# A change to a kernel

A Trainium2 kernel in raw Bass. Each change is traced through the code before it is run; then its result is given, and at the end why.

## The inputs

From the reference program:

~~~python
D_MODEL = 1024
BATCH = 1
SEQ = 512
DEPTH = 2
N_MIXERS = 2
N_POOL_LAYERS = (DEPTH + N_MIXERS - 1) // N_MIXERS
N_MLA_LAYERS = DEPTH // N_MIXERS
EXPAND = 2
POOL_WIDTH = EXPAND * D_MODEL
POOL_WINDOWS = (2, 4, 8, 16)
N_POOL_GROUPS = len(POOL_WINDOWS)
POOL_GROUP = POOL_WIDTH // N_POOL_GROUPS
N_HEADS = 16
QK_NOPE_DIM = 128
QK_ROPE_DIM = 64
QK_HEAD_DIM = QK_NOPE_DIM + QK_ROPE_DIM
V_HEAD_DIM = 128
Q_LORA_RANK = 384
KV_LORA_RANK = 256
MLA_WIDTH = N_HEADS * V_HEAD_DIM
MLA_IN_WIDTH = Q_LORA_RANK + KV_LORA_RANK + QK_ROPE_DIM + MLA_WIDTH
ROPE_THETA = 10000.0
Q_BLOCK = 128
EPS = 1e-6
DEPTH_2 = 1
ATT_PATTERNS = ((128, 1), (512, 4), (2048, 16))
ATT_GROUPS = len(ATT_PATTERNS)
ATT_HEADS = 8
ATT_HEAD_DIM = 64
ATT_WIDTH = ATT_HEADS * ATT_HEAD_DIM
ATT_BLOCK = 128
RWKV_WIDTH = D_MODEL
RWKV_HEAD_DIM = 64
RWKV_HEADS = RWKV_WIDTH // RWKV_HEAD_DIM
DECAY_LORA = 64
AAA_LORA = 64
GATE_LORA = 160
D_FF = 2816
CONV_WIDTH = 3
N_BRANCHES = 2
RMS_EPS = 1e-6
def setup_inputs(seed=0):
    out = dict(first_inputs(seed))
    for name, value in second_inputs(seed + 1).items():
        if name != "x":
            out[name + "_2"] = value
    return out
def setup_inputs(seed=0):
    import zlib
    import numpy as np
    out = dict(_drawn_inputs(seed))
    spreads = {}
    factors = {'pool_norm': 3.812,
     'pool_scale': 6.007,
     'mla_norm': 8.0,
     'mla_q_norm': 8.0,
     'mla_kv_norm': 8.0,
     'b_ada_2': 2.833,
     'norm1_w_2': 6.232,
     'b_gate_2': 8.0,
     'w2_2': 173.986,
     'a0_2': 8.0,
     'k_k_2': 200.0,
     'k_a_2': 8.0,
     'lnx_w_2': 200.0,
     'lnx_b_2': 200.0,
     'norm2_w_2': 29.568,
     'conv_b_2': 64.0,
     'w0_2': 7.651,
     'w_att_out_2': 2.76}
    for name, (base, spread) in spreads.items():
        noise = np.random.default_rng([zlib.crc32(name.encode()), seed]).standard_normal(out[name].shape)
        drawn = base * np.exp(spread * noise) if base else spread * noise
        out[name] = __import__('jax').numpy.asarray(drawn.astype(out[name].dtype))
    for name, factor in factors.items():
        out[name] = (out[name] * factor).astype(out[name].dtype)
    return out
~~~

## The kernel

This version passes the check below. Parts that the changes do not touch are left out, as marked.

~~~python
from contextlib import ExitStack, nullcontext
import numpy as np
import concourse.bass as bass
from concourse import mybir
P = 128
S = 512
D = 1024
DT = D // P
EPS = 1e-6
POOL_WINDOWS = (2, 4, 8, 16)
PAD = 16
HEADS = 16
# ... lines 13 to 21 left out
CH = 64
CHUNKS = S // CH
PAIRS = D // P
RWKV_IN = 3 * D + 64 + 64 + 160
GATE0 = ATT_IN + RWKV_IN
GN_EPS = 64e-5
D_FF = 2816
# ... lines 29 to 34 stand in the diff
TWO_PI = (6.28125, 0.00193500518798828125, 3.0199159795074593e-07)
PI_IN = 3.14159250259399414
F32 = mybir.dt.float32
F32R = mybir.dt.float32r
# ... lines 39 to 52 left out
VEC_ALL = sum(r for _, r in VEC_ROWS)
VEC_TILES = -(-VEC_ALL // P)
STREAM = [("pool", 4, 6), ("pool_out", 2, 4), ("lat", 1, 4), ("mz", 1, 2), ("heads", 1, 26), ("mla_out", 2, 2),
          ("att", 3, 6), ("lora", 1, 2), ("rkv", PAIRS, 3), ("mix", 4, 2), ("wo", 2, 2), ("up", 11, 2),
          ("down", 2, 6)]
STRIP0 = {}
for _name, _n, _m in STREAM:
    STRIP0[_name] = sum(n * m for _, n, m in STREAM[:len(STRIP0)])
# ... lines 61 to 112 left out
        before = sum(2 if k % m != 1 else 1 for k in range(n + 1) if (k - n) % 2 == 0)
        return (STRIP0[ph] // 2 + before) * 16
    before = STRIP0[ph] // 2 + j // 2 + 1
# ... lines 116 to 139 left out
LEVELS = (
# ... lines 141 to 167 left out
def build(nc, a, out):
    with ExitStack() as ctx:
        def sb(name, shape, dt=F32, stack=None):
            return (stack or ctx).enter_context(nc.sbuf_tensor(name, shape, dt))
        sems = {}
        def sem(name):
            if name not in sems:
                sems[name] = ctx.enter_context(nc.semaphore(name))
            return sems[name]
        bank = [ctx.enter_context(nc.psum_tensor(f"bank{b}", [P, S], F32)) for b in range(8)]
# ... lines 178 to 188 left out
        sq = sb("sq", [P, 2 * S])
# ... lines 190 to 205 left out
        key_floor, key_rise = spare[:, 12:13], spare[:, 13:14]
# ... lines 207 to 210 left out
        gneps_c = sb("gneps_c", [P, 1])
# ... lines 212 to 214 left out
        def tile(buf, i):
            return buf[:, i * S:(i + 1) * S]
# ... lines 217 to 260 left out
        with ExitStack() as st:
# ... lines 262 to 274 left out
                fac0 = sb("fac0", [P, 32], F32, st2)
                zden = sb("zden", [P, 32], F32, st2)
            with ExitStack() as st2:
                yr = sb("yr", [P, PAIRS * S], F32, st2)
                with ExitStack() as st3:
                    wlow = sb("wlow", [P, S], F32, st3)
                    glow = sb("glow", [P, 2 * S], F32, st3)
                    lw2 = sb("lw2", [P, P], F32, st3)
                    lg2 = sb("lg2", [P, 2 * P], F32, st3)
                    mid = sb("mid", [P, CHUNKS], F32, st3)
                    fade = [sb(f"fade{b}", [P, CHUNKS], F32, st3) for b in range(2)]
                    pcol = [sb(f"pcol{b}", [P, 16], F32, st3) for b in range(3)]
                    aT = [sb(f"aT{b}", [P, S], F32, st3) for b in range(2)]
                    rT = [sb(f"rT{b}", [P, S], F32, st3) for b in range(2)]
                    bonus = [sb(f"bonus{b}", [P, S], F32, st3) for b in range(2)]
                    vT = [sb(f"vT{b}", [P, S], F32, st3) for b in range(2)]
                    vtok = sb("vtok", [P, S], F32, st3)
                    bN = [sb("bN", [P, S], F32, st3), tile(xT, 4)]
                    kN = sb("kN", [P, S], F32, st3)
                    bT = sb("bT", [P, S], F32, st3)
                    kkT = sb("kkT", [P, S], F32, st3)
                    Gak = sb("Gak", [P, S], F32, st3)
                    Gqb = [sb("Gqb", [P, S], F32, st3), tile(xT, 5)]
                    Gqk = sb("Gqk", [P, S], F32, st3)
                    rhs = sb("rhs", [P, CH], F32, st3)
# ... lines 300 to 306 stand in the diff
                    lwd = sb("lwd", [P, S], F32, st3)
                    restart = sb("restart", [P, S], F32, st3)
                    inv_D = sb("inv_D", [P, S], F32, st3)
                    inv_DA = sb("inv_DA", [P, S], F32, st3)
                    inv_U = sb("inv_U", [P, S], F32, st3)
                    inv_E16 = sb("inv_E16", [P, S], F32, st3)
                    inv_E32 = sb("inv_E32", [P, S], F32, st3)
                    glowL = sb("glowL", [P, S], F32R, st3)
                    lw2L = sb("lw2L", [P, P], F32R, st3)
                    lg2L = sb("lg2L", [P, 2 * P], F32R, st3)
                    aa = inv
# ... lines 318 to 320 left out
                    gn_x, gn_y, gn_sq, gn_dev = inv_DA, inv_U, inv_E16, inv_E32
# ... lines 322 to 342 left out
        V, A, G, M = nc.vector, nc.scalar, nc.gpsimd, nc.tensor
        products_done, raw_split = sem("products_done"), sem("raw_split")
        raw_loaded = [sem(f"raw_loaded{b}") for b in range(2)]
        evac = [sem(f"bank_taken{b}") for b in range(4)]
# ... lines 347 to 349 left out
        fill = lambda ph, b: FILL0[ph][b]
        def out_tile_taken(ph, t):
            b = (t // 2 % 2) * 2 + t % 2
            return evac[b], fill(ph, b) + t // 4 + 1
        def lora_loads(p):
            return ((lw2[0:64, :], a["w2_2"][0, :, p * P:(p + 1) * P]),
                    (lw2[64:128, :], a["a2_2"][0, :, p * P:(p + 1) * P]))
        def gate_bank(p):
            return bank[6 if p < PAIRS - 1 else 2]
        def gate_dst(p, j):
# ... lines 360 to 365 stand in the diff
            return (whi3, wlo3) if i % 2 else (whi[1], wlo[1])
        def mix_gate(i, j, half):
            if i % 2 == 0:
                return tile((sq, hf)[j], half)
# ... lines 370 to 386 left out
        LAT = ((0, 256), (256, 256), (512, 128), (640, 64))
# ... lines 388 to 448 left out
        def _(sp):
# ... lines 450 to 455 left out
            for ph, n, m in STREAM:
# ... lines 457 to 464 left out
                def load_strips(i):
                    for j in range(m):
                        s = STRIP0[ph] + i * m + j
                        par = s % 2 if ph == "rkv" else j % 2
# ... lines 469 to 471 left out
                        if src is None:
                            for t in range(2):
                                c0 = (GATE0 if j == 2 else ATT_IN) + t * D + i * P
                                sp.dma_start(dst[:, :, t * P:(t + 1) * P], w_in2[:, :, c0:c0 + P])\
                                    .then_inc(raw_loaded[par], 16)
                            continue
                        sp.dma_start(dst, src).then_inc(raw_loaded[par], 16)
# ... lines 479 to 504 left out
        def _(pool):
# ... lines 506 to 547 left out
            def split_ready(i, j):
                if i == 0 or (i, j) == (1, 1):
                    pool.wait_ge(products_done, done_value(STRIP0["mix"] - 1, 1))
                if i == 1 and j == 1:
                    pool.wait_ge(sem("rk.bon"), PAIRS)
# ... lines 553 to 557 left out
            def split_tile(hi, lo, x, signal):
                G.tensor_scalar(hi, x, 1.0, 1.0, ALU.mult, ALU.mult)
                pool.drain()
                G.tensor_tensor(lo, x, f32(hi), ALU.subtract).then_inc(sem(signal), 1)
# ... lines 562 to 592 left out
            def split_strips(ph, n, m, i):
                    for j in range(m):
                        s = STRIP0[ph] + i * m + j
                        par = s % 2 if ph == "rkv" else j % 2
                        _, K, W = strip_source(ph, i, j)
                        pool.wait_ge(raw_loaded[par], loaded_value(ph, i, j, m))
# ... lines 599 to 614 left out
                        else:
                            mid = first_half(K) * W
                            parts = [[x[:, c] for x in (r, h, l)] for c in (slice(0, mid), slice(mid, K * W))]
                        for r_, h_, l_ in parts:
                            G.tensor_scalar(h_, r_, 1.0, 1.0, ALU.mult, ALU.mult)
                            pool.drain()
                            G.tensor_tensor(l_, r_, f32(h_), ALU.subtract).then_inc(raw_split, 1)
# ... lines 622 to 657 left out
        def act_rms(act, name, width, src=None):
            if src is None:
                act.wait_ge(sem("norm.sum"), NORM0[name]["sum"] + 1)
            A.activation(rms4[:, :], bank[7][:, 0:4] if src is None else src, ACT.Sqrt, scale=1.0 / width, bias=eps_c[:, 0:1]).then_inc(sem("norm.rms"), 1)
# ... lines 662 to 679 left out
            pe.wait_ge(sem("norm.sq"), NORM0[name]["sq"] + n)
# ... lines 681 to 705 left out
        def add_squares(dve, name, d, which=None):
            dve.wait_ge(sem("norm.sq"), NORM0[name]["sq"] + (d if which is None else 2 * d + which) + 1)
            acc, x = (tile(hf, 0) if which else inv[:, :]), tile(sq, d % 2 if which is None else which)
            dve.drain()
            add = V.tensor_tensor(acc, acc, x, ALU.add) if d else V.tensor_copy(acc, x)
            add.then_inc(sem("norm.acc"), 1)
        def dve_inverse(dve, name):
            dve.wait_ge(sem("norm.rms"), NORM0[name]["rms"] + 1)
            V.reciprocal(rinv4[:, :], rms4[:, :]).then_inc(sem("norm.inv"), 1)
# ... lines 715 to 747 left out
        def _(pe):
# ... lines 749 to 765 left out
            def bank_free(ph, b, n):
                if isinstance(n, int) and fill(ph, b) + n == 0:
                    return
                pe.wait_ge(evac[b], fill(ph, b) + n)
# ... lines 770 to 883 left out
            for j in range(2, 4):
                s, par, w = STRIP0["lat"] + j, j % 2, LAT[j][1]
                bank_free("lat", par * 2, 1)
                product(bank[par * 2][0:w, :], par, w, 0, w, h_out, half_at=1, strip=s).then_inc(products_done, 1)
# ... lines 888 to 981 left out
            def attention(i):
                def scores(qb):
                    w = (qb + 1) * P
                    if qb > 0:
                        pe.wait_ge(sem("m.exp"), i * 8 + 2 * qb)
# ... lines 987 to 995 left out
                def turned(u):
                    qb, h = divmod(u, 2)
                    U = i * 8 + u
# ... lines 999 to 1076 left out
            for g in range(3):
# ... lines 1078 to 1090 left out
                def scores(u):
                    U = units_before + u
                    if U >= 4:
                        pe.wait_ge(sem("att.exp"), U - 2)
# ... lines 1095 to 1136 left out
                def values_taken(banks):
                    for b in banks:
                        pe.wait_ge(evac[b], fill("att", b) + 3 * g + 3)
                def turned(u):
                    U = units_before + u
                    pe.wait_ge(sem("att.exp"), U + 1)
# ... lines 1143 to 1206 left out
            def rkv_slice(p, odd, n):
                z, k = divmod(n, DT)
                z = (1, 0, 2)[z]
                s, W, c0 = STRIP0["rkv"] + p * 3 + z // 2, (256, 256, P)[z], z % 2 * P
                slot = (odd + z // 2) % 2
                if k == 0:
                    bank_free("rkv", z, p)
# ... lines 1214 to 1230 left out
            def lora_products(q):
                pe.wait_ge(sem("lw.ld"), (q + 1) * 32)
                if q == 0:
                    pe.wait_ge(sem("lora.act"), 1)
# ... lines 1235 to 1241 stand in the diff
                pe.wait_ge(sem("lw.split"), q + 1)
                pe.wait_ge(sem("wlow.split"), 1)
                for n, (w, x) in enumerate(((lw2H, wlowH), (lw2H, wlowL), (lw2L, wlowH))):
                    for rows, dst in ((slice(0, 64), lora_bank(q)), (slice(64, 128), bank[7])):
                        mm = M.matmul(dst[:, :], w[rows, :], x[rows, :], start=(n == 0), stop=(n == 2))
                mm.then_inc(sem("rk.lora"), 1)
            def key_norms(q):
# ... lines 1249 to 1255 stand in the diff
            def bonus_sums(q):
                pe.wait_ge(sem("rk.bon"), q + 1)
                if q >= 2:
                    pe.wait_ge(sem("gt.taken"), 2 * q + 2)
                M.matmul(bank[6][:, :], same[64][:, :], Rr[:, :], start=True, stop=True)\
                    .then_inc(sem("rk.bs"), 1)
            def variances(p):
                pe.wait_ge(sem("gn.q"), p + 1)
                M.matmul(bank[4][:, :], same[64][:, :], gn_sq[:, :], start=True, stop=True).then_inc(sem("gn.v"), 1)
            def gate(p, bonus_taken):
                pe.wait_ge(sem("lg.ld"), (p + 1) * 64)
                pe.wait_ge(sem("rk.bonus"), bonus_taken)
                pe.wait_ge(sem("rk.y"), p + 1)
                dst = gate_bank(p)
# ... lines 1270 to 1276 left out
            def wide_part(q):
                def rkv(lo, hi):
# ... lines 1279 to 1281 left out
                rkv(0, 2)
                if q >= 2:
                    variances(q - 2)
                rkv(2, 8)
# ... lines 1286 to 1290 left out
                rkv(8, 16)
                if q >= 2:
                    key_norms(q)
                rkv(16, 20)
# ... lines 1295 to 1298 left out
                rkv(20, 24)
                if q == 1:
                    key_norms(1)
            def gates(q):
                pe.wait_ge(evac[0], fill("rkv", 0) + q + 1)
                for n in range(3 * DT):
                    gate_part(q, n)
                pe.wait_ge(sem("rk.bonus"), q)
# ... lines 1307 to 1309 left out
            def mix_part(kind, i, half, k, n):
                K, dst = (4 if kind == "a" else PAIRS), bank[MIX_BANK[kind][i % 2][half]]
                if n == 0 and k == 0:
                    if i >= 2:
                        pe.wait_ge(sem("mx.att_taken" if kind == "a" else "mx.r_taken"), 2 * (i - 2) + half + 1)
                    elif (kind, i, half) == ("r", 0, 1):
# ... lines 1316 to 1321 stand in the diff
                    strip_ready(STRIP0["mix"] + 2 * i + (kind == "r"), int(k > 0))
                if n == 0 and half == 0 and i == 0:
                    if kind == "a":
                        pe.wait_ge(sem("mx.at"), k + 1)
# ... lines 1326 to 1357 left out
            def chunk_products(dst, left, right, lo=0, hi=CHUNKS, start=None):
                for c in range(lo, hi):
                    cs = slice(c * CH, (c + 1) * CH)
                    for rows in HEAD_ROWS:
                        R = right[rows, 0:CH] if right is identity or right is centre else right[rows, cs]
# ... lines 1363 to 1365 left out
            def gram(q, name):
                b, left, right = {"D": (1, bT, aT[q % 2]), "A": (0, aT[q % 2], bT), "ak": (7, kkT, aT[q % 2]),
                                  "qb": (0, bT, rT[q % 2]), "qk": (7, kkT, rT[q % 2])}[name]
                if name == "D":
                    pe.wait_ge(sem("rk.kr"), q + 1)
                    pe.wait_ge(evac[1], fill("rkv", 1) + min(q + 1 + (q == 0), PAIRS))
                elif name == "A":
                    pe.wait_ge(sem("gt.taken"), 2 * q + 2)
                    pe.wait_ge(evac[0], fill("rkv", 0) + min(q + 1 + (q == 0), PAIRS))
                elif name == "ak":
                    pe.wait_ge(sem("rk.sig"), min(q + 1 + (q == 0), PAIRS))
                elif name == "qb":
                    pe.wait_ge(sem("rk.ge"), q * 8 + GRAM_TAKEN["E32"])
                elif name == "qk":
                    pe.wait_ge(sem("rk.te"), q * 3 + 2)
                chunk_products(bank[b], left, right).then_inc(sem("rk.gram"), 1)
            def turn(b, x, signal, by=identity):
                chunk_products(bank[b], x, by).then_inc(sem(signal), 1)
            def level(q, k, w):
                left, right, _ = LEVELS[k][w]
                if k == 0 and w == 0:
                    pe.wait_ge(sem("rk.ge"), q * 8 + GRAM_TAKEN["DA"])
                elif k == 0:
                    pe.wait_ge(sem("rk.bonus"), min(q + (q == 0), PAIRS))
# ... lines 1390 to 1396 left out
                               identity if right == "I" else inv_t[right]).then_inc(sem(f"inv.pe{w}"), 1)
# ... lines 1398 to 1443 left out
            def started(b, left, right, hi=CHUNKS):
                return chunk_products(bank[b], left, right, 0, hi, start=0)
            def chain(p):
                par = p % 2
# ... lines 1448 to 1455 left out
                    else:
                        beside_last_chain(2 * step)
                        beside_last_chain(2 * step + 1)
                pe.wait_ge(sem("rk.ge"), p * 8 + GRAM_TAKEN["qk"])
# ... lines 1460 to 1473 stand in the diff
                    if c > 0:
                        pe.wait_ge(sem("sq.st"), p * (CHUNKS - 1) + c)
                        each_head(bank[2][:, cs], aT[par][:, cs], state, False).then_inc(sem("sq.r"), 1)
                        each_head(bank[3][:, cs], state, rT[par][:, cs], False)
                    between(c * 3)
                    pe.wait_ge(sem("sq.re"), p * CHUNKS + c + 1)
                    each_head(bank[5][:, cs], inverse[par][:, cs], rhs, True).then_inc(sem("sq.sa"), 1)
                    between(c * 3 + 1)
                    pe.wait_ge(sem("sq.se"), p * CHUNKS + c + 1)
                    if c + 1 < CHUNKS:
                        mm = each_head(bank[4][:, cs], bN[par][:, cs], sa, False)
# ... lines 1485 to 1489 left out
                    mm = each_head(bank[3][:, cs], sa, Gqb[par][:, cs], False)
                    if c + 1 == CHUNKS:
# ... lines 1492 to 1502 left out
            pe.wait_ge(evac[0], fill("rkv", 0) + 1)
# ... lines 1504 to 1507 left out
            for step in range(1, 24):
                prepare(0, step)
                for n in range(*GATES_BESIDE.get(step, (0, 0))):
# ... lines 1511 to 1517 stand in the diff
                if p + 2 < PAIRS:
                    wide_part(p + 2)
                    gates(p + 2)
# ... lines 1521 to 1586 left out
            pe.wait_ge(sem("norm.sq"), n0["sq"] + DT)
# ... lines 1588 to 1590 left out
        def _(act):
# ... lines 1592 to 1610 left out
            for g in range(4):
                s0 = STRIP0["pool"] + 6 * g
                for t in range(4):
# ... lines 1614 to 1617 left out
                    A.copy(upad[n % 2][:, PAD:PAD + S], bank[t][:, :]).then_inc(evac[t], 1)
# ... lines 1619 to 1629 left out
            A.activation(tile(ang, 1), tile(ang, 0), ACT.Sin, scale=0.5).then_inc(sem("trig.s"), 1)
            def take_latent(t):
                s, half, b = ((0, 0, 0), (0, 1, 1), (1, 0, 2), (1, 1, 3), (2, 1, 0))[t]
                product_ready(STRIP0["lat"] + s, half)
                A.copy(lat_t[t], bank[b][:, :]).then_inc(evac[b], 1)
# ... lines 1635 to 1638 left out
            A.activation(tile(hf, 0), lat_t[3], ACT.Square).then_inc(sem("norm.sq"), 1)
            take_latent(4)
            act.drain()
            A.activation(tile(hf, 1), lat_t[4], ACT.Square).then_inc(sem("norm.sq"), 1)
# ... lines 1643 to 1657 left out
            def take_queries(i):
                head_products("q", i, 0)
                for h in range(2):
                    b = HEAD_USE[f"q{h}", i][0]
                    A.copy(tile(qT, h), bank[b][:, :]).then_inc(evac[b], 1)
            def take_keys(i):
                head_products("kv", i, 0)
                for h in range(2):
                    b = HEAD_USE[f"k{h}", i][0]
                    A.activation(tile(kT, h), bank[b][:, :], ACT.Copy, scale=QK_SCALE).then_inc(evac[b], 1)
            def take_values(i):
# ... lines 1669 to 1671 left out
                for n, name in enumerate(("va", "vb")):
                    b = HEAD_USE[name, i][0]
                    A.copy(vN[:, n * 512:(n + 1) * 512], bank[b][:, :]).then_inc(evac[b], 1)
            def take_condition(i):
                b = HEAD_USE["ada", i][0]
                act.wait_ge(sem("ada.col"), i + 1)
                A.copy(ada[:, i * 6:(i + 1) * 6], bank[b][:, 0:6]).then_inc(evac[b], 1)
            def upper_part(t):
                act.wait_ge(sem("m.y"), t // 2 * 4 + 4)
                A.copy(y2H[:, t * S:(t + 1) * S], tile(zm, t)).then_inc(sem("m.hi"), 1)
            def attention(i):
                def exponentials(u):
# ... lines 1684 to 1687 left out
                    A.activation(prob[n][:, 0:w], score_bank[u % 2][:, 0:w], ACT.Exp, bias=stat[:, n:n + 1],
                                 accum_out=stat[:, 4 + n:5 + n]).then_inc(sem("m.exp"), 1)
                def take_turned(u):
# ... lines 1691 to 1694 left out
                    A.copy(probT[u % 2][:, 0:w], turn_bank[:, 0:w]).then_inc(sem("m.te"), 1)
# ... lines 1696 to 1764 left out
            for g in range(3):
# ... lines 1766 to 1776 left out
                def exponentials(u):
                    h, blocks = units[u]
                    U = units_before + u
# ... lines 1780 to 1782 left out
                    for qb, kb0, nk, c0 in att_rows(blocks):
                        n = g * 32 + qb * ATT_HEADS + h
                        ex = A.activation(ap_[U % 2][:, c0:c0 + nk * P], bank[score_slot(U)][:, c0:c0 + nk * P],
                                          ACT.Exp, bias=nmax[:, n:n + 1], accum_out=den[:, n:n + 1])
                    ex.then_inc(sem("att.exp"), 1)
                exponentials(0)
                exponentials(1)
                for b in range(4):
                    product_ready(sg + 5, b // 2)
                    A.copy(tile(av, b), bank[b][:, :]).then_inc(evac[b], 1)
                def take_pair(u):
                    h = units[u][0]
                    act.wait_ge(sem("att.pv"), units_before + u + 1)
                    A.copy(tile(num[g], h // 2), bank[7][:, :]).then_inc(sem("att.num"), 1)
# ... lines 1797 to 1804 left out
            act.wait_ge(sem("att.exp"), units_before)
# ... lines 1806 to 1818 left out
            A.activation(fac[:, :], fac[:, :], ACT.Exp).then_inc(sem("st.e"), 1)
# ... lines 1820 to 1830 left out
                    act.dma_start(dst, src).then_inc(sem("lw.ld"), 16)
            def sigmoids(q):
                act.wait_ge(sem("rk.lora"), q + 1)
                if q > 0:
# ... lines 1835 to 1841 stand in the diff
                    act.wait_ge(sem("cmb.pe"), pr)
                for g in range(3):
                    f = (fac0 if g == 0 else fac[:, 32 * g:32 * g + 32])[:, :]
                    f = f.rearrange("p (k h) -> p k h", k=4)[:, :, 2 * pr:2 * pr + 2]
                    A.copy(spread[g][:, :].rearrange("p (k h e) -> p k h e", k=4, h=2),
                           f.unsqueeze(3).to_broadcast([P, 4, 2, 64])).then_inc(sem("cmb.f"), 1)
                if pr == 0:
                    act.wait_ge(evac[2], fill("lora", 2) + 1)
                    A.activation(wlow[0:64, :], wlow[0:64, :], ACT.Tanh).then_inc(sem("lora.act"), 1)
                if pr == 1:
                    for b in (0, 3):
                        act.wait_ge(evac[b], fill("lora", b) + 1)
                    A.activation(tile(glow, 0), tile(glow, 0), ACT.Sigmoid)
                    for r0 in (64, 32):
                        A.activation(glow[r0:r0 + 32, S:2 * S], glow[0:32, S:2 * S], ACT.Sigmoid)
                    A.activation(glow[0:32, S:2 * S], glow[0:32, S:2 * S], ACT.Sigmoid).then_inc(sem("lora.act"), 1)
# ... lines 1858 to 1866 left out
            def load_mix_gates(i):
                act.wait_ge(sem("gt.kept"), 16 * (2 * i + 2))
                if i < 2:
                    act.wait_ge(sem("rk.bon"), PAIRS)
# ... lines 1871 to 1877 left out
            def mix_gates(i):
                act.wait_ge(sem(f"mx.gates{i % 2}"), i // 2 * 64 + 64)
                for j in range(2):
                    for half in range(2):
                        g = mix_gate(i, j, half)
# ... lines 1883 to 1905 stand in the diff
                A.activation(out_[:, :], bank[z][:, :], ACT.Copy, scale=pcol[q % 3][:, 11 + z:12 + z])\
                    .then_inc(sem(f"rk.first{z}"), 1)
            def wide_part(q):
                more = q < PAIRS
# ... lines 1910 to 1918 left out
                if more:
                    act.wait_ge(sem("rk.bon"), q)
                    first_term(q, 1, Kr)
# ... lines 1922 to 1925 left out
                if more:
                    act.wait_ge(sem("rk.bs"), q)
                    first_term(q, 0, Rr)
                    key_lengths(q)
                    act.wait_ge(sem("rk.bonus"), q - 1)
                    act.wait_ge(sem("rk.tv"), q - 1)
                    first_term(q, 2, vT[q % 2])
            def take_gate(q, turn):
# ... lines 1934 to 1940 left out
                A.copy(tile(xT, q % 2 * 2 + j), gate_dst(q, j)[:, :]).then_inc(sem("gt.taken"), 1)
# ... lines 1942 to 1944 left out
            def chain(p):
                def take_right_side(c):
                    act.wait_ge(sem("sq.r"), p * CHUNKS + c + 1)
                    A.copy(rhs[:, :], bank[2][:, c * CH:(c + 1) * CH]).then_inc(sem("sq.re"), 1)
                for c in range(CHUNKS):
                    cs = slice(c * CH, (c + 1) * CH)
                    take_right_side(c)
                    act.wait_ge(sem("sq.sa"), p * CHUNKS + c + 1)
                    A.copy(sa[:, :], bank[5][:, cs]).then_inc(sem("sq.se"), 1)
                    if c + 1 < CHUNKS:
                        act.wait_ge(sem("sq.s"), p * (CHUNKS - 1) + c + 1)
# ... lines 1956 to 1959 left out
                A.activation(gn_y[:, :], bank[3][:, :], ACT.Copy, scale=SCAN_SCALE ** -2).then_inc(sem("gn.y"), 1)
                A.activation(gn_sq[:, :], bank[3][:, :], ACT.Square, scale=SCAN_SCALE ** -2).then_inc(sem("gn.q"), 1)
# ... lines 1962 to 1966 left out
            act.wait_ge(sem("rk.bon"), 1)
# ... lines 1968 to 1994 left out
            with act.Fori(0, 11) as i:
                s0 = STRIP0["up"] + i * 2
                for t in range(4):
# ... lines 1998 to 2000 left out
                    A.activation(tile(sq if t < 2 else hf, t % 2), bank[t][:, :], ACT.Identity,
                                 scale=dcol("conv_w_2", n + 4 * FT), bias=dcol("conv_b_2", n))\
                        .then_inc(sem("up.tap"), 1)
                    if t >= 2:
                        act.wait_ge(evac[t - 2], fill("up", t - 2) + i + 1)
# ... lines 2006 to 2010 left out
            for d in range(DT - 1):
# ... lines 2012 to 2014 left out
                A.activation(tile(sq, d % 2), xt[d], ACT.Square).then_inc(sem("norm.sq"), 1)
# ... lines 2016 to 2025 left out
            for t in (1, 3):
                y = ytok[:, t * D:(t + 1) * D]
                A.activation(y, y, ACT.Copy, scale=rinv4[:, t:t + 1]).then_inc(sem("fin.act"), 1)
        @block.vector
        def _(dve):
# ... lines 2031 to 2111 left out
            def residual(ph, strips, last, name, gate=None, squares=(None,)):
                for t in range(DT):
                    product_ready(STRIP0[ph] + t // 4 * 2 * strips + t // 2 % 2 * strips + last, t % 2)
                    b = t // 2 % 2 * 2 + t % 2
                    add = V.tensor_tensor(xt[t], bank[b][:, :], xt[t], ALU.add) if gate is None else \
                        V.scalar_tensor_tensor(xt[t], bank[b][:, :], ada[:, gate + t:gate + t + 1], xt[t],
                                               ALU.mult, ALU.add)
                    add.then_inc(evac[b], 1)
# ... lines 2120 to 2156 left out
            V.reciprocal(over_rms4("n_kv")[:, :], ms4[:, :]).then_inc(sem("norm.inv"), 1)
# ... lines 2158 to 2170 left out
            def take_ropes(i):
# ... lines 2172 to 2176 left out
                V.tensor_tensor(qrope[:, :], tile(sq, 0), tile(sq, 1), ALU.add).then_inc(sem("qrope"), 1)
            def lower_part(t):
                dve.wait_ge(sem("m.hi"), t + 1)
                V.tensor_tensor(tile(y2L, t), tile(zm, t), f32(y2H[:, t * S:(t + 1) * S]),
                                ALU.subtract).then_inc(sem("m.lo"), 1)
            def attention(i):
# ... lines 2183 to 2200 left out
                def divide(u):
                    w, n = (u // 2 + 1) * P, u % 4
                    dve.wait_ge(sem("m.exp"), i * 8 + u + 1)
# ... lines 2204 to 2283 left out
            def take_out(g):
                for j in range(2):
                    product_ready(HEAD_S["o", g], j)
                    b = HEAD_USE[f"o{j}", g][0]
                    V.tensor_tensor(xt[2 * g + j], bank[b][:, :], xt[2 * g + j], ALU.add).then_inc(evac[b], 1)
# ... lines 2289 to 2324 left out
            for g in range(3):
                units = att_units(g)
                def maxima(u):
                    h, blocks = units[u]
                    U = units_before + u
# ... lines 2330 to 2332 left out
                    for run in runs:
                        qb, _, nk, c0 = run[0]
# ... lines 2335 to 2340 left out
                def take_turned(u):
                    U = units_before + u
# ... lines 2343 to 2387 left out
            def by_chunk(x):
                return x.rearrange("p (c t) -> p c t", c=CHUNKS)
            def masked(dst, x, name):
                m = chunk_mask[name][:, :].unsqueeze(1).to_broadcast([P, CHUNKS, CH])
                return V.tensor_tensor(by_chunk(dst[:, :]), by_chunk(x[:, :]), m, ALU.mult)
            def columns_of(q):
                pc = pcol[q % 3]
                V.tensor_copy(pc[:, 0:3], vec[:, mu:mu + 24].rearrange("p (j r) -> p j r", j=3)[:, :, q:q + 1])
                w0 = VEC0["w0_2"]
                V.tensor_copy(pc[:, 3:10], vec[:, w0:w0 + 56].rearrange("p (j r) -> p j r", j=7)[:, :, q:q + 1])
                V.tensor_copy(pc[:, 10:11], one_minus_ka[:, q:q + 1])
                V.tensor_copy(pc[:, 11:14], one_minus_mu[:, 0:24].rearrange("p (j r) -> p j r", j=3)[:, :, q:q + 1])
                dve.drain()
                V.memset(pc[:, 14:15], 0.0).then_inc(sem("rk.pc"), 1)
            def take_product(q, z, out_):
                pc = pcol[q % 3]
                product_ready(STRIP0["rkv"] + q * 3 + z // 2, (1, 0, 1)[z])
                if q >= 1:
                    dve.wait_ge(sem(f"rk.first{z}"), q)
                    V.scalar_tensor_tensor(out_[:, 1:S], bank[z][:, 0:S - 1], pc[:, z:z + 1], out_[:, 1:S],
                                           ALU.mult, ALU.add).then_inc(evac[z], 1)
                else:
                    shifted(bank[z], pc[:, z:z + 1], pc[:, 11 + z:12 + z], out_[:, :]).then_inc(evac[z], 1)
# ... lines 2411 to 2467 stand in the diff
                dve.drain()
            def wide_part(q):
                more = q < PAIRS
                if q >= 2:
                    dve.wait_ge(sem("gn.y"), q - 1)
# ... lines 2473 to 2480 left out
                if more:
                    take_product(q, 0, Rr)
# ... lines 2483 to 2486 left out
            def prepared(q):
# ... lines 2488 to 2494 left out
                def take_level(k):
                    for w, (_, _, to) in enumerate(LEVELS[k]):
# ... lines 2497 to 2534 left out
            def combine(pr):
# ... lines 2536 to 2543 left out
                V.tensor_tensor(tile(at, pr).rearrange("p (q b) -> p b q", b=4), n_[1].rearrange("p (b q) -> p b q", b=4),
                                n_[0].rearrange("p (q b) -> p b q", b=4), ALU.add).then_inc(sem("att.at"), 1)
# ... lines 2546 to 2579 left out
            for i in range(4):
                for half in range(2):
                    g = mix_gate(i, 0, half)
                    dve.wait_ge(sem("mx.sig"), i * 4 + half + 1)
# ... lines 2584 to 2586 left out
                for half in range(2):
                    y, g = mix_gate(i, 0, half), mix_gate(i, 1, half)
                    dve.wait_ge(sem("mx.sig"), i * 4 + half + 3)
# ... lines 2590 to 2603 left out
            with dve.Fori(0, 11) as i:
                for t in range(4):
# ... lines 2606 to 2611 left out
                    V.scalar_tensor_tensor(acc[:, 2:S], u[:, 0:S - 2], dcol("conv_w_2", n), acc[:, 2:S],
                                           ALU.mult, ALU.add).then_inc(evac[t], 1)
# ... lines 2614 to 2625 left out
            for t in range(DT):
                product_ready(STRIP0["down"] + t // 4 * 6 + t // 2 % 2 * 3 + 2, t % 2)
                b = t // 2 % 2 * 2 + t % 2
                V.scalar_tensor_tensor(xt[t], bank[b][:, :], ada[:, 5 * DT + t:5 * DT + t + 1], xt[t],
                                       ALU.mult, ALU.add).then_inc(evac[b], 1)
# ... lines 2631 to 2663 left out
~~~

## The check

Each version is built for the chip and then run in the instruction-level simulator with its race detector on. The run must end, and the outputs must be finite and agree with the reference within bounds. A version can fail by a data race, a semaphore race, a deadlock, NaN or inf, wrong values, a read of memory that it has not written, or a refusal by the build. The simulator fills memory that was never written with NaN and refuses most reads of bytes that still belong to an earlier tile.

## Change 1, to the kernel above

~~~diff
--- before.py
+++ after.py
@@ -29,6 +29,7 @@
 FT = D_FF // P
 DOWN_K = (8, 8, 6)
 SCAN_SCALE = 2.0 ** -20
+DECAY_RATE = float(np.exp(-0.5))
 KEY_MIN = 1e-12
 BIG = 1e30
 ROUND = 1.5 * 2.0 ** 23
@@ -300,7 +301,7 @@
                     sa = sb("sa", [P, CH], F32, st3)
                     state = sb("state", [P, CH], F32, st3)
                     cc = sb("cc", [P, S], F32, st3)
-                    kk = sb("kk", [P, S], F32, st3)
+                    sb("beside_keys", [P, S], F32, st3)
                     epos = sb("epos", [P, S], F32, st3)
                     Rr = sb("Rr", [P, S], F32, st3)
                     Kr = sb("Kr", [P, S], F32, st3)
@@ -360,6 +361,10 @@
             return bank[GATE_BANK[min(p, 2)][j]]
         def lora_bank(q):
             return bank[5 if q else 3]
+        def deviation_tile(p):
+            return bank[4] if p < PAIRS - 1 else gn_dev
+        def decay_tiles(q):
+            return (lwd if q == 0 else bank[5], cc if q == 0 else bank[5], epos if q < 2 else bank[5])
         def mix_slot(kind, i):
             if kind == "a":
                 return whi[0], wlo[0]
@@ -1235,7 +1240,7 @@
                     pe.wait_ge(evac[3], fill("lora", 3) + 1)
                     pe.wait_ge(sem("att.num"), 12)
                 else:
-                    pe.wait_ge(sem("rk.sig"), q)
+                    pe.wait_ge(sem("rk.kr"), q)
                 if q == 1:
                     pe.wait_ge(sem("cmb.used"), 4)
                     pe.wait_ge(sem("gt.taken"), 1)
@@ -1249,7 +1254,9 @@
                 pe.wait_ge(sem("rk.sq"), q + 1)
                 if q == 0:
                     pe.wait_ge(sem("rk.sig"), 1)
-                elif q >= 2:
+                else:
+                    pe.wait_ge(sem("rk.bon"), q)
+                if q >= 2:
                     pe.wait_ge(sem("gn.q"), q - 1)
                 M.matmul(bank[3][:, :], same[64][:, :], tile(sq, 0), start=True, stop=True)\
                     .then_inc(sem("rk.ss"), 1)
@@ -1316,6 +1323,7 @@
                         pe.wait_ge(sem("rk.y"), PAIRS)
                     elif (kind, i, half) == ("r", 1, 0):
                         pe.wait_ge(sem("gn.s"), PAIRS)
+                        pe.wait_ge(sem("rk.y"), PAIRS)
                     elif (kind, i, half) == ("r", 1, 1):
                         pe.wait_ge(sem("rk.y"), PAIRS + 1)
                 if n == 0 and half == 0 and k in (0, first_half(K)):
@@ -1460,14 +1468,15 @@
                 pe.wait_ge(sem("rk.te"), p * 3 + 3)
                 pe.wait_ge(evac[2], fill("rkv", 2) + min(p + 2, PAIRS))
                 started(2, Gak, vtok).then_inc(sem("sq.r"), 1)
-                pe.wait_ge(sem("rk.nr"), min(p + 2, PAIRS))
-                started(3, vtok, Gqk)
                 if p >= 1:
-                    pe.wait_ge(sem("gn.s"), p)
+                    pe.wait_ge(sem("rk.y"), p + 1)
                 else:
                     pe.wait_ge(sem("gt.taken"), 4)
                 started(4, kN, vtok, hi=CHUNKS - 1)
+                pe.wait_ge(sem("rk.bon"), min(p + 2, PAIRS))
+                started(3, vtok, Gqk)
                 pe.wait_ge(sem("inv.dve"), (p + 1) * TAKEN_ALL)
+                pe.wait_ge(sem("rk.kr"), min(p + 2, PAIRS))
                 pe.wait_ge(sem("rk.sig"), min(p + 2, PAIRS))
                 for c in range(CHUNKS):
                     cs = slice(c * CH, (c + 1) * CH)
@@ -1511,7 +1520,7 @@
                     if n == 0:
                         pe.wait_ge(sem("cmb.used"), 4)
                     if n == 3 * DT:
-                        pe.wait_ge(sem("rk.sig"), 2)
+                        pe.wait_ge(sem("rk.ex"), 2)
                     gate_part(1, n)
             for p in range(PAIRS):
                 chain(p)
@@ -1835,7 +1844,10 @@
                     act.wait_ge(sem("rk.kr"), q)
                 pc = pcol[q % 3]
                 act.wait_ge(sem("rk.pc"), q + 1)
-                A.activation(lwd[:, :], lora_bank(q)[:, :], ACT.Sigmoid, bias=pc[:, 3:4])
+                rate = A.activation(lwd[:, :], lora_bank(q)[:, :], ACT.Sigmoid, bias=pc[:, 3:4])
+                if q:
+                    rate = A.activation(bank[5][:, :], bank[5][:, :], ACT.Sigmoid, bias=pc[:, 3:4])
+                rate.then_inc(sem("rk.rate"), 1)
                 A.activation(aa[:, :], bank[7][:, :], ACT.Sigmoid, bias=pc[:, 4:5]).then_inc(sem("rk.sig"), 1)
             for pr in range(4):
                 if pr >= 1:
@@ -1883,23 +1895,30 @@
                         A.activation(g, g, ACT.Sigmoid, bias=col("b_gate_2", j * DT + i * 2 + half))\
                             .then_inc(sem("mx.sig"), 1)
             def key_squares(q):
-                act.wait_ge(sem("rk.kk"), q + 1)
-                A.activation(tile(sq, 0), kk[:, :], ACT.Square).then_inc(sem("rk.sq"), 1)
+                act.wait_ge(sem("rk.pc"), q + 1)
+                act.wait_ge(evac[1], fill("rkv", 1) + q + 1)
+                A.activation(tile(sq, 0), Kr[:, :], ACT.Square, scale=pcol[q % 3][:, 5:6]).then_inc(sem("rk.sq"), 1)
             def key_lengths(q):
                 act.wait_ge(sem("rk.ss"), q + 1)
-                A.activation(tile(sq, 1), bank[3][:, :], ACT.Relu, bias=key_floor)
+                A.activation(bank[3][:, :], bank[3][:, :], ACT.Relu, bias=key_floor)
                 act.drain()
-                A.activation(tile(sq, 1), tile(sq, 1), ACT.Sqrt, bias=key_rise).then_inc(sem("rk.nr"), 1)
+                A.activation(bank[3][:, :], bank[3][:, :], ACT.Sqrt, bias=key_rise).then_inc(sem("rk.nr"), 1)
             def decays(q):
+                _, sums, grown = decay_tiles(q)
                 act.wait_ge(sem("rk.lp"), q + 1)
-                A.activation(epos[:, :], cc[:, :], ACT.Exp)
-                A.activation(fade[q % 2][:, 0:CHUNKS - 1], fade[q % 2][:, 0:CHUNKS - 1], ACT.Exp)
-                A.activation(lwd[:, :], lwd[:, :], ACT.Exp)
-                act.drain()
-                A.activation(cc[:, :], cc[:, :], ACT.Exp, scale=-1.0).then_inc(sem("rk.ex"), 1)
+                A.activation(lwd[:, :], lwd[:, :], ACT.Exp, scale=-DECAY_RATE)
+                A.activation(fade[q % 2][:, 0:CHUNKS - 1], fade[q % 2][:, 0:CHUNKS - 1], ACT.Exp, scale=-DECAY_RATE)
+                if q:
+                    A.activation(cc[:, :], sums[:, :], ACT.Exp, scale=DECAY_RATE)
+                    act.drain()
+                    A.activation(grown[:, :], sums[:, :], ACT.Exp, scale=-DECAY_RATE).then_inc(sem("rk.ex"), 1)
+                else:
+                    A.activation(grown[:, :], sums[:, :], ACT.Exp, scale=-DECAY_RATE)
+                    act.drain()
+                    A.activation(cc[:, :], sums[:, :], ACT.Exp, scale=DECAY_RATE).then_inc(sem("rk.ex"), 1)
             def deviations(p):
                 act.wait_ge(sem("gn.v"), p + 1)
-                A.activation(gn_dev[:, :], bank[4][:, :], ACT.Sqrt, scale=1.0 / 64, bias=gneps_c[:, 0:1])\
+                A.activation(deviation_tile(p)[:, :], bank[4][:, :], ACT.Sqrt, scale=1.0 / 64, bias=gneps_c[:, 0:1])\
                     .then_inc(sem("gn.s"), 1)
             def first_term(q, z, out_):
                 product_ready(STRIP0["rkv"] + q * 3 + z // 2, (1, 0, 1)[z])
@@ -2411,57 +2430,60 @@
                 dve.drain()
             def take_key(q):
                 take_product(q, 1, Kr)
-                V.tensor_scalar(kk[:, :], Kr[:, :], pcol[q % 3][:, 5:6], None, ALU.mult).then_inc(sem("rk.kk"), 1)
             def log_decays(q):
-                dve.wait_ge(sem("rk.sig"), q + 1)
-                V.tensor_scalar(lwd[:, :], lwd[:, :], -float(np.exp(-0.5)), None, ALU.mult)
-                dve.drain()
-                V.tensor_tensor_scan(cc[:, :], restart[:, :], lwd[:, :], 0.0, ALU.mult, ALU.add)
-                dve.drain()
-                V.tensor_copy(mid[:, :], cc[:, CH // 2 - 1:S:CH])
-                dve.drain()
-                V.tensor_tensor(by_chunk(cc[:, :]), by_chunk(cc[:, :]),
+                rates, sums, _ = decay_tiles(q)
+                dve.wait_ge(sem("rk.rate"), q + 1)
+                V.tensor_tensor_scan(sums[:, :], restart[:, :], rates[:, :], 0.0, ALU.mult, ALU.add)
+                dve.drain()
+                V.tensor_copy(mid[:, :], sums[:, CH // 2 - 1:S:CH])
+                dve.drain()
+                V.tensor_tensor(by_chunk(sums[:, :]), by_chunk(sums[:, :]),
                                 mid[:, :].unsqueeze(2).to_broadcast([P, CHUNKS, CH]), ALU.subtract)
                 dve.drain()
-                V.tensor_tensor(fade[q % 2][:, 0:CHUNKS - 1], cc[:, CH - 1:S - CH:CH], mid[:, 1:CHUNKS], ALU.add)
-                V.tensor_tensor(lwd[:, :], cc[:, :], lwd[:, :], ALU.subtract).then_inc(sem("rk.lp"), 1)
+                V.tensor_tensor(fade[q % 2][:, 0:CHUNKS - 1], sums[:, CH - 1:S - CH:CH], mid[:, 1:CHUNKS], ALU.add)
+                V.tensor_tensor(lwd[:, :], sums[:, :], lwd[:, :], ALU.subtract).then_inc(sem("rk.lp"), 1)
             def key_directions(q):
+                lengths = bank[3]
                 dve.wait_ge(sem("rk.nr"), q + 1)
-                V.reciprocal(tile(sq, 1), tile(sq, 1))
-                dve.drain()
-                V.tensor_tensor(kk[:, :], kk[:, :], tile(sq, 1), ALU.mult)
+                V.reciprocal(lengths[:, :], lengths[:, :])
+                dve.drain()
+                V.scalar_tensor_tensor(lengths[:, :], Kr[:, :], pcol[q % 3][:, 5:6], lengths[:, :], ALU.mult, ALU.mult)
                 dve.drain()
             def decayed_keys(q):
                 pc, par = pcol[q % 3], q % 2
+                direction = change = key = bank[3]
+                dve.wait_ge(sem("rk.sig"), q + 1)
                 dve.wait_ge(sem("rk.ex"), q + 1)
-                V.scalar_tensor_tensor(aT[par][:, :], kk[:, :], -1.0, lwd[:, :], ALU.mult, ALU.mult)
-                V.tensor_tensor(bT[:, :], kk[:, :], aa[:, :], ALU.mult)
-                dve.drain()
-                V.tensor_tensor(bT[:, :], bT[:, :], cc[:, :], ALU.mult)
-                V.tensor_scalar(aa[:, :], aa[:, :], pc[:, 6:7], pc[:, 10:11], ALU.mult, ALU.add)
-                dve.drain()
-                V.tensor_tensor(Kr[:, :], Kr[:, :], aa[:, :], ALU.mult)
-                dve.drain()
-                V.scalar_tensor_tensor(kkT[:, :], Kr[:, :], SCAN_SCALE, cc[:, :], ALU.mult, ALU.mult)
-                V.scalar_tensor_tensor(rT[par][:, :], Rr[:, :], SCAN_SCALE, epos[:, :], ALU.mult, ALU.mult)\
+                V.scalar_tensor_tensor(aT[par][:, :], direction[:, :], -1.0, lwd[:, :], ALU.mult, ALU.mult)
+                dve.drain()
+                V.tensor_tensor(direction[:, :], direction[:, :], cc[:, :], ALU.mult)
+                dve.drain()
+                V.tensor_tensor(bT[:, :], direction[:, :], aa[:, :], ALU.mult).then_inc(sem("rk.ab"), 1)
+                dve.drain()
+                V.tensor_scalar(change[:, :], aa[:, :], pc[:, 6:7], pc[:, 10:11], ALU.mult, ALU.add)
+                dve.drain()
+                V.tensor_tensor(key[:, :], Kr[:, :], change[:, :], ALU.mult)
+                dve.drain()
+                V.scalar_tensor_tensor(kkT[:, :], key[:, :], SCAN_SCALE, cc[:, :], ALU.mult, ALU.mult)
+                V.scalar_tensor_tensor(rT[par][:, :], Rr[:, :], SCAN_SCALE, decay_tiles(q)[2][:, :], ALU.mult, ALU.mult)\
                     .then_inc(sem("rk.kr"), 1)
                 dve.drain()
-                V.scalar_tensor_tensor(Rr[:, :], Kr[:, :], pc[:, 7:8], Rr[:, :], ALU.mult, ALU.mult)\
+                V.scalar_tensor_tensor(Rr[:, :], key[:, :], pc[:, 7:8], Rr[:, :], ALU.mult, ALU.mult)\
                     .then_inc(sem("rk.bon"), 1)
             def take_bonus(q):
                 dve.wait_ge(sem("rk.bs"), q + 1)
                 V.tensor_tensor(bonus[q % 2][:, :], bank[6][:, :], vT[q % 2][:, :], ALU.mult).then_inc(sem("rk.bonus"), 1)
             def finished(p):
-                x, pc = gn_x, pcol[p % 3]
+                dev, pc = deviation_tile(p), pcol[p % 3]
                 dve.wait_ge(sem("gn.s"), p + 1)
-                V.reciprocal(gn_dev[:, :], gn_dev[:, :])
-                dve.drain()
-                V.scalar_tensor_tensor(x[:, :], gn_y[:, :], pc[:, 8:9], gn_dev[:, :], ALU.mult, ALU.mult)
-                dve.drain()
-                V.scalar_tensor_tensor(x[:, :], x[:, :], pc[:, 9:10], bonus[p % 2][:, :], ALU.add, ALU.add)
+                V.reciprocal(dev[:, :], dev[:, :])
+                dve.drain()
+                V.scalar_tensor_tensor(dev[:, :], gn_y[:, :], pc[:, 8:9], dev[:, :], ALU.mult, ALU.mult)
+                dve.drain()
+                V.scalar_tensor_tensor(gn_x[:, :], dev[:, :], pc[:, 9:10], bonus[p % 2][:, :], ALU.add, ALU.add)
                 dve.drain()
                 dve.wait_ge(sem("rk.g"), p + 2)
-                V.tensor_tensor(tile(yr, p), x[:, :], gate_bank(p)[:, :], ALU.mult).then_inc(sem("rk.y"), 1)
+                V.tensor_tensor(tile(yr, p), gn_x[:, :], gate_bank(p)[:, :], ALU.mult).then_inc(sem("rk.y"), 1)
                 dve.drain()
             def late_row(k):
                 split(tile(rH, k), tile(rL, k), tile(yr, k)).then_inc(sem("mx.late"), 1)
~~~

### Trace

1. The hunks in order.
 - `DECAY_RATE`: a constant.
 - `kk` becomes an unnamed-in-code buffer `beside_keys` of the same size.
 - `deviation_tile`, `decay_tiles`: choose bank 4 or `gn_dev`, and `lwd`/`cc`/`epos` or bank 5.
 - `lora_products`: waits `rk.kr` q instead of `rk.sig` q.
 - `key_norms`: adds `rk.bon` q for q ≥ 1 (bank 3).
 - mix: adds `rk.y` PAIRS for ("r",1,0).
 - `chain`: bank 4 now waits `rk.y` p+1, bank 3 waits `rk.bon`, and `rk.kr` is added before the loop.
 - initial gates: `rk.ex` 2 replaces `rk.sig` 2.
 - `sigmoids`: adds an in-place sigmoid on bank 5 and `rk.rate`.
 - ACT: `key_squares` reads `Kr`; `key_lengths` works in bank 3; `decays` and `deviations` use the new tiles.
 - DVE: `rk.kk` is gone; `log_decays`, `key_directions`, `decayed_keys` and `finished` are rewritten, with a new `rk.ab`.

2. Space and names. `beside_keys` has the shape of `kk`, so the layout does not move. The printed uses of `kk` are all replaced, and the sole printed waiter of `rk.kk` goes with its increment. `rk.ab` is only incremented. Closed.

3. Arithmetic of the decays. Before, `lwd` held -e^-0.5·sigmoid, `cc` its centred sum, and `lwd` became `cc - lwd`. Now the sums are of the positive sigmoid, and the factor is in `scale=-DECAY_RATE`. `epos` was exp(cc), now exp(-rate·sums). `cc` was exp(-cc), now exp(+rate·sums). `fade` and `lwd` take the minus sign too. `mid` and `restart` are linear in the scale. The values agree.

4. Key arithmetic. `Square` with scale column 5 gives (Kr·k_k)², the former kk². `key_directions` forms `Kr*col5*(1/length)`. `aT` is -direction·`lwd`; `bT` is direction·`cc`·`aa`; key is Kr·(aa·col6+col10); `kkT`, `rT` and the bonus `Rr` follow. `Kr` is no longer overwritten with the changed key, and `Rr` now reads `key`. The same products result.

5. Operand legality. Every DVE instruction with a PSUM input has one tensor from PSUM: the scan pairs `restart` with bank 5; `lwd = sums - lwd` pairs bank 5 with SBUF; `rT` pairs `Rr` with bank 5; `finished` pairs `gn_y` with bank 4, bank 4 with `bonus`, then `gn_x` with the gate bank. The Trainium skill's PSUM page allows at most one such input, and requires 4-byte writes; all are fp32. Closed.

6. Does the second sigmoid spoil the first's input? For q ≥ 1 ACT reads bank 5 into `lwd`, then reads bank 5 and writes it in place. Only a write after a read is involved, with no wait or drain between the two. `rk.rate` sits on the second, so `lwd` is covered by it as well. DVE's scan then starts on bank 5 while ACT reads bank 7: different banks. Likely closed.

7. Drains on DVE. The scan, `mid` and the subtract each have a drain after them. `direction*cc`, `bT`, `change`, `key` are each followed by `dve.drain()` before bank 3 is read or overwritten. `finished` drains after each step. On ACT, Relu and Sqrt in bank 3 are separated by a drain. In `decays` for q ≥ 2, `cc` reads bank 5 before the drain and the in-place Exp follows it. Closed.

8. Bank 5, by pair. For q = 1 PE writes it; `gt.taken` 1 and `rk.kr` 1 stand before. `epos` is `grown`, so bank 5 is dead at `rk.ex` 2, the value the initial gate waits for at `n == 3 * DT`. Chain 0 waits `gt.taken` 4, then `rk.kr` 2. For q = 2, `lora_products(2)` comes after chain 0, whose PE wait `sq.se` 8 shows ACT has taken bank 5. It stays live until `rT` reads it, which raises `rk.kr` to 3, and chain 1 waits `rk.kr` min(3, 8) before the first `bank[5]` product. For p = 7 the value is 8. Closed for the printed users.

9. Bank 7 under the weaker-looking wait: `rk.kr` q is raised after `dve.wait_ge(sem("rk.sig"), q + 1)` of pair q-1, so it implies `rk.sig` q. `aa`, `lwd`, `cc` and `epos` of pair q-1 are also read by then. Closed.

10. Bank 3. `key_norms(1)` waits `rk.bon` 1; `key_norms(q)` for q ≥ 2 also waits `gn.q` q-1, and ACT's Square is the last reader of chain q-2's outputs. The lengths, direction, change and key live there until `rk.bon`. Chain p places `started(3, ...)` after `rk.bon` min(p+2, 8). Pair 0 loads its lora product there, and `rk.sig` 1 guards it. Closed.

11. `key_squares` timing. `evac[1]` is raised on the last write of `take_product(q, 1, Kr)`, and `rk.pc` q+1 covers column 5. For q = 0 it is on the instruction `shifted` returns; its body is left out. The next overwrite of `Kr` waits `rk.bon` q, after all DVE reads and, through `rk.nr`, after ACT's own read. `sq` tile 0 is rewritten after `rk.ss`. Closed as far as printed.

12. Bank 4. ACT writes the deviation into bank 4; `finished(p)` reads and writes it, then raises `rk.y`. Is `rk.y` p+1 the right count? `("r",1,1)` waits PAIRS + 1 and `gate(p)` waits p+1 before reusing bank 6, which `finished(p-1)` reads; so there is one extra initial increment and `finished(p-1)` gives p+1. Chain 1 waits 2, chain 7 waits 8, which is `finished(6)`. Pair 7 uses `gn_dev`, and the mix tile waits both `gn.s` 8 and `rk.y` 8. No overlap.

13. Can that wait deadlock? `finished(p)` needs `rk.g` p+2, from `gate(p)` on PE, which must precede chain p+1's bank 4 product. The calls of `gate` are left out. `gates(p+2)` precedes chain p+1 and refills bank 6 for its later half (`rk.bonus` q is its wait), which suggests `gate(p)` was handled by then; for p = 6 the printed lines do not show it. No cycle is shown.

14. `rk.ex` 2 in the initial loop needs DVE's `log_decays(1)` during `prepare(0, ...)`. Gram D of pair 0 waits `evac[1]` for two rkv takes, and gram A likewise on `evac[0]`, so DVE has been through much of pair 1's wide part before the grams. The exact call of `log_decays(1)` is left out. `rk.bon`, `rk.kr` in chain p concern pair p+1; nothing printed makes `decayed_keys(p+1)` depend on chain p's loop, and gram D of p+1 inside that chain waits the same `rk.kr`.

15. Weighing. No certain fault was found; the arithmetic holds and each longer PSUM lifetime has a matching wait. The riskiest access is the chain's write to bank 5 and bank 4 after their new uses, closed by `rk.kr` min(p+2, PAIRS) and `rk.y` p+1. The remaining risk is a cycle through the unseen order of `gate(6)` or `log_decays(1)`. The forecast is a pass.

Verdict before the run: it passes the check (chance of passing: 79 in 100).

### Result

The version passed the check. It also gave the right result on a Trainium2 chip.

## Why change 1 passed

A near version failed with a data race:

~~~text
RaceCondition: Single-core race (core 0)
WRITE(Rr) without proper synchronization with prior op READ(fac0) which is Activation instruction #500, but this WRITE is only synchronized with Activation instructions through #495.
Prior Instruction I-15466 : ACT TensorCopy wait:S[cmb.pe]>=2 out=[dt.float32@ap0_set:[[512, 128], [1, 512]]] in=[dt.float32@fac0_set+4:[[32, 128], [8, 4], [1, 2], [0, 64]]]  update:S[cmb.f]++1
[cut]
~~~

From that version to this one (the hunks that bear on the fault; 7 others are left out):

~~~diff
--- before.py
+++ after.py
@@ -302,4 +302,5 @@
                     state = sb("state", [P, CH], F32, st3)
                     cc = sb("cc", [P, S], F32, st3)
+                    sb("beside_keys", [P, S], F32, st3)
                     epos = sb("epos", [P, S], F32, st3)
                     Rr = sb("Rr", [P, S], F32, st3)
~~~

The place where the near version broke was the SBUF layout. Dropping `kk` outright moves `epos`, `Rr` and all that follows down by one `[P, S]` tile. The line `sb("beside_keys", [P, S], F32, st3)` keeps them at their old offsets.

The near version lacks that line, and its message pairs WRITE(Rr) with READ(fac0), Activation instruction #500. The read has `wait:S[cmb.pe]>=2` and `fac0_set+4`, which fits `A.copy(spread[g]...` at `pr == 2`, `g == 0`. `fac0` belongs to an earlier, closed stack, so its bytes are reused. `Rr` had slid onto them. Its writer was ordered only through #495; it is likely DVE's pair 0 `take_product(q, 0, Rr)`, as the message does not name it.

In the passing layout the old `epos` place, where `Rr` had slid, holds `epos` again. Its only printed writer is ACT's `decays`, defined after the loop of `fac0` copies and so called later, with the `act.drain()` of `key_lengths(0)` between.

The deciding rule, from code and message: names that share bytes need an order between the old reader and the new writer. The seven other differing hunks are not printed, and no run shown isolates the pad line.

The trace in hindsight. The forecast was right. Step 2 decided it: "`beside_keys` has the shape of `kk`, so the layout does not move" is the fact that separates this version from the near one. It did not ask which earlier tile lies under the following buffers, and the last step ranked banks 4 and 5 as riskiest instead.

The recounts hold: `sq.se` 8 for chain 0, `rk.kr` min(3, 8) for chain 1, `rk.y` 8 for chain 7.

Step 12's extra initial `rk.y` increment, step 13's order of `gate(6)`, step 14's call of `log_decays(1)` and step 11's `shifted` rest on left-out lines. The pass settles the deadlock doubts of steps 13 and 14.

To carry over. When a change frees an SBUF buffer from a stack that reuses a closed stack's bytes, check which later buffers move, onto which old tile, and whether the new first writer is ordered after that tile's last reader.
